# A change to a kernel

A Trainium2 kernel in raw Bass. Each change is traced through the code before it is run; then its result is given, and at the end why.

## The inputs

From the reference program:

~~~python
D_MODEL = 1024
BATCH = 1
SEQ = 512
DEPTH = 1
HEAD_DIM = 64
NSA_HEADS = 8
NSA_KV_GROUPS = 2
FOX_HEADS = 8
ROT_DIM = HEAD_DIM // 4
ROPE_THETA = 500000.0
CMP_BLOCK = 32
CMP_STRIDE = 16
SEL_BLOCK = 64
N_SEL = 8
WINDOW = 512
Q_BLOCK = 128
N_EXPERTS = 32
TOP_K = 4
D_FF = D_MODEL
SWIGLU_ALPHA = 1.702
SWIGLU_LIMIT = 7.0
MOE_BLOCK = 128
NORM_EPS = 1e-6
NEG = -1e30
FORCE_BONUS = 1e4
NSA_Q = NSA_HEADS * HEAD_DIM
NSA_KV = NSA_KV_GROUPS * HEAD_DIM
NSA_GATE = NSA_HEADS * 3
FOX_W = FOX_HEADS * HEAD_DIM
IN_SIZES = [NSA_Q, NSA_KV, NSA_KV, NSA_KV, NSA_KV, NSA_KV, NSA_KV, NSA_GATE, FOX_W, FOX_W, FOX_W, FOX_HEADS, D_MODEL, D_MODEL]
IN_COLS = sum(IN_SIZES)
IN_SPLITS = [int(v) for v in np.cumsum(IN_SIZES)[:-1]]
kernel_name = 'hybrid_nsa_fox_moe_block'
_drawn_inputs = setup_inputs
def setup_inputs(seed: int = 0) -> dict:
    key = jax.random.key(seed)
    ks = jax.random.split(key, 20)
    L, D, E, F = DEPTH, D_MODEL, N_EXPERTS, D_FF
    nrm = lambda k, shape: jax.random.normal(k, shape, jnp.float32)
    return {
        'x': nrm(ks[0], (BATCH, SEQ, D)),
        'positions': jax.random.randint(ks[1], (BATCH, 1), 0, 1024, jnp.int32) + jnp.arange(SEQ, dtype=jnp.int32)[None, :],
        'norm1_g': 1.0 + 0.02 * nrm(ks[2], (L, D)),
        'w_in': nrm(ks[3], (L, D, IN_COLS)) * D ** -0.5,
        'cmp_pos_emb': 0.1 * nrm(ks[4], (L, 2, CMP_BLOCK, HEAD_DIM)),
        'cmp_w1': nrm(ks[5], (L, 2, CMP_BLOCK * HEAD_DIM, HEAD_DIM)) * (CMP_BLOCK * HEAD_DIM) ** -0.5,
        'cmp_w2': nrm(ks[6], (L, 2, HEAD_DIM, HEAD_DIM)) * HEAD_DIM ** -0.5,
        'fox_f_bias': 2.0 + 0.5 * nrm(ks[7], (L, FOX_HEADS)),
        'w_proj_nsa': nrm(ks[8], (L, NSA_Q, D)) * NSA_Q ** -0.5,
        'w_proj_fox': nrm(ks[9], (L, FOX_W, D)) * FOX_W ** -0.5,
        'w_out': nrm(ks[10], (L, D, D)) * D ** -0.5,
        'norm2_g': 1.0 + 0.02 * nrm(ks[11], (L, D)),
        'router_w': nrm(ks[12], (L, D, E)) * D ** -0.5,
        'router_b': 0.01 * nrm(ks[13], (L, E)),
        'expert_w1': nrm(ks[14], (L, E, D, 2 * F)) * D ** -0.5,
        'expert_b1': 0.01 * nrm(ks[15], (L, E, 2 * F)),
        'expert_w2': nrm(ks[16], (L, E, F, D)) * F ** -0.5,
        'expert_b2': 0.01 * nrm(ks[17], (L, E, D)),
        'norm_f_g': 1.0 + 0.02 * nrm(ks[18], (D,)),
    }
def setup_inputs(seed=0):
    import zlib
    import numpy as np
    out = dict(_drawn_inputs(seed))
    spreads = {}
    factors = {'expert_b1': 8.0, 'expert_b2': 8.0, 'norm_f_g': 2.908}
    for name, (base, spread) in spreads.items():
        noise = np.random.default_rng([zlib.crc32(name.encode()), seed]).standard_normal(out[name].shape)
        drawn = base * np.exp(spread * noise) if base else spread * noise
        out[name] = __import__('jax').numpy.asarray(drawn.astype(out[name].dtype))
    for name, factor in factors.items():
        out[name] = (out[name] * factor).astype(out[name].dtype)
    return out
~~~

## The kernel

This version passes the check below. Parts that the changes do not touch are left out, as marked.

~~~python
from contextlib import ExitStack
import numpy as np
import concourse.bass as bass
from concourse import mybir
F32 = mybir.dt.float32
BF16 = mybir.dt.bfloat16
F16 = mybir.dt.float16
I32 = mybir.dt.int32
ALU = mybir.AluOpType
ACT = mybir.ActivationFunctionType
AX = mybir.AxisListType
P = 128
S = 512
D = 1024
NT = S // P
NK = D // P
DH = 64
NH = 8
G = 2
HPG = NH // G
CB, CS = 32, 16
NC = (S - CB) // CS + 1
ROT = DH // 4
E = 32
TOPK = 4
F = D
TG = 32
NG = 3
CAP = NG * TG
# ... lines 30 to 35 left out
EARLY, FIRST = NT - 1, 2 * TG
HOT_PARTS = {EARLY - 1: ((0, 4), (4, E)), EARLY: ((0, 4), (4, 16), (16, E))}
# ... lines 38 to 45 left out
N_VW = P + NH * 3 + NH
NCP = 32
P_OFF = {3: 0, 2: 512, 0: 896, 1: 1024}
P_LEN = 1280
# ... lines 50 to 60 left out
    def link(self, ins):
        ins.then_inc(self.sem, 1)
        self.n += 1
        self.eng.wait_ge(self.sem, self.turn + self.n)
    def enter(self, i, per):
        self.turn, self.first, self.per = i * per, self.n, per
# ... lines 67 to 81 left out
        self.bank = dict(names)
        self.at = {}
# ... lines 84 to 104 left out
def hybrid_block(nc, x, positions, norm1_g, w_in, cmp_pos_emb, cmp_w1, cmp_w2, fox_f_bias, w_proj_nsa,
                 w_proj_fox, w_out, norm2_g, router_w, router_b, expert_w1, expert_b1, expert_w2,
                 expert_b2, norm_f_g, rope_freqs, out):
    with ExitStack() as ctx:
        def sb(name, shape, dt=F32):
            return ctx.enter_context(nc.sbuf_tensor(name, shape, dt))
        def sem(name):
            return ctx.enter_context(nc.semaphore(name))
# ... lines 113 to 117 left out
        ring = sb("ring", [P, 12, 2048])
# ... lines 119 to 135 left out
        w_fox = staged(0, 3, NK, P)
        xs = sb("xs", [P, NT, D])
# ... lines 138 to 143 stand in the diff
        oT_nsa = sb("oT_nsa", [P, PAIRS, S])
        oT_fox = sb("oT_fox", [P, PAIRS, S])
        kT_sel_all = sb("kT_sel", [P, G, S])
        kT_win_all = sb("kT_win", [P, G, S])
# ... lines 148 to 154 left out
        def decay_of(h, t):
            w = P * (t + 1)
            if h == 0:
                return decay_hi[:, P_OFF[t]:P_OFF[t] + w]
            return decay_hi[:, P_LEN:P_LEN + w] if t == 1 else decay_lo[:, P_OFF[t]:P_OFF[t] + w]
# ... lines 160 to 175 stand in the diff
        v_cmp = sb("v_cmp", [G * NCP, P])
        gates = sb("gates", [P, NH * 3, NT])
        g1 = sb("g1", [P, NK])
        f_bias = sb("f_bias", [P, NH])
# ... lines 180 to 191 left out
        ps = ctx.enter_context(nc.psum_tensor("ps", [P, 8, 512], F32))
# ... lines 193 to 201 left out
        small_loaded = sem("small_loaded")
        pos_loaded = sem("pos_loaded")
        w_kv_loaded = sem("w_kv_loaded")
        w_small_loaded = sem("w_small_loaded")
        w_cmp_loaded = sem("w_cmp_loaded")
# ... lines 207 to 221 left out
        x_normed = sem("x_normed")
# ... lines 223 to 249 left out
        pT_hi_ready = sem("pT_hi_ready")
        decay_of_ready = sem("decay_of_ready")
# ... lines 252 to 259 stand in the diff
        qk_f = qk[:, :, :].rearrange("p a s -> p (a s)")
        gate_sig = [qk[:, 2 * b:2 * b + 2, :] for b in range(2)]
        b_rows = pT_f[:, 0:UP_B + DOWN_B]
# ... lines 263 to 269 stand in the diff
        w_r = v_sel[:, :, :].rearrange("p a b -> p (a b)")[:, 0:NK * E].rearrange("p (c e) -> p c e", c=NK)
        rt = [kk[:, g, :].rearrange("p (a t e) -> p a t e", a=4, t=NT) for kk in (kT_sel_all, kT_win_all) for g in range(G)]
# ... lines 272 to 274 left out
        value = v_sel[:, :, :].rearrange("p a b -> p (a b)")[:, NK * E:2 * NK * E].bitcast(F16).rearrange(
# ... lines 276 to 280 left out
        earlier, ones = (v_win[:, n, :].bitcast(F16)[:, 0:P] for n in range(2))
# ... lines 282 to 285 left out
        ss2, rs2, tmp3, tmp4, n_over, r_sum = (small2[:, 96 + 4 * n:100 + 4 * n] for n in range(6))
# ... lines 287 to 292 left out
        now_x, now_half, now_quarter = ([idx[:, 3 * E + 2 * n + b:3 * E + 2 * n + b + 1] for b in range(2)] for n in range(3))
        half_of, quarter_of = v_win[:, 3, 108:109], v_win[:, 3, 109:110]
        extra = v_fox[0:1, 3, :].bitcast(I32)
# ... lines 296 to 302 stand in the diff
            return [v[:, 1024 * n:1024 * n + 1024] for n in range(v.shape[1] // 1024)]
        oTn_f = oT_nsa[:, :, :].rearrange("p a s -> p (a s)")
# ... lines 305 to 310 left out
        yb = [v[:, 0:768] for v in halves(hT_f[:, 2048:4096])]
# ... lines 312 to 315 left out
        idx_q = pc_f[:, 0:NG * E].bitcast(I32).rearrange("p (e g) -> p e g", g=NG)
# ... lines 317 to 322 left out
        HC, HC_FIRST, FIRST_X, SLOTS_AT, SECOND_X = 0, 3, 2, 6, 7
# ... lines 324 to 332 left out
        def table_of(e, end):
            return ps[0:CAP, 0 if end <= HOT_PARTS[EARLY][0][1] else 1, 4 * e:4 * end].rearrange("p (e v) -> p e v", v=4)
# ... lines 335 to 337 left out
        def bias_of(e, first, n):
            col = b_cols[:, first:first + n].rearrange("p (k e) -> p k e", e=E)
            return col[:, :, e:e + 1] if isinstance(e, int) else col[:, :, bass.ds(e, 1)]
        now_b = cmp_one[:, :, :, :].rearrange("p a b c -> p (a b c)")
        up_now, down_now = (now_b[:, 32 * n:32 * n + w // TG].unsqueeze(2) for n, w in enumerate((UP_B, DOWN_B)))
# ... lines 343 to 361 stand in the diff
        router_loaded = sem("router_loaded")
        mix_full = sem("mix_full")
        mix_sig = sem("mix_sig")
        mix_free = sem("mix_free")
        mix_used = sem("mix_used")
        out_full = sem("out_full")
# ... lines 368 to 377 left out
        x2_stored = sem("x2_stored")
        pos_full = sem("pos_full")
        hot_ready = sem("hot_ready")
        table_full = sem("table_full")
        rows_ready = sem("rows_ready")
        parts_taken = sem("parts_taken")
        bias_turned = sem("bias_turned")
# ... lines 385 to 389 left out
        table_stored, last_table_stored = sem("table_stored"), sem("last_table_stored")
        idx_ready = sem("idx_ready")
        slabs_loaded = [sem("slabs_loaded%d" % b) for b in range(6)]
# ... lines 393 to 398 stand in the diff
        count_taken = sem("count_taken")
        spread_full = sem("spread_full")
# ... lines 401 to 416 left out
        ov_pe = sem("ov_pe")
        ov_dve = sem("ov_dve")
        ov_act = sem("ov_act")
        ov_y = sem("ov_y")
# ... lines 421 to 430 left out
        def _(sp):
# ... lines 432 to 505 left out
            def load_mix(c, b):
                w, s = w_mix[b], w_mix_loaded[b]
                for a in range(G):
                    src = w_proj_nsa[0].rearrange("(a i d) n -> a d i n", a=G, d=DH)[a]
                    sp.dma_start(w["pn"][a * DH:(a + 1) * DH, :, :], src[:, :, bass.ds(P * c, P)]).then_inc(s, 16)
                src = w_proj_fox[0].rearrange("(k p) n -> p k n", p=P)
                sp.dma_start(w["pf"][:, :, :], src[:, :, bass.ds(P * c, P)]).then_inc(s, 16)
# ... lines 513 to 515 left out
            for q in range(4):
                rows = b_rows[TG * q:TG * q + TG, :]
                sp.dma_start(rows[:, 0:UP_B].rearrange("e (n m) -> e n m", n=2),
                             expert_b1[0].rearrange("e (n j m) -> j e n m", n=2, j=4)[q]).then_inc(b_loaded, 16)
                sp.dma_start(rows[:, UP_B:UP_B + 512], expert_b2[0][:, q % 2 * 512:q % 2 * 512 + 512]).then_inc(b_loaded, 16)
                sp.dma_start(rows[:, UP_B + 512:], expert_b2[0][:, 256 * q:256 * q + 256]).then_inc(b_loaded, 16)
# ... lines 522 to 526 left out
            sp.dma_start(g2, norm2_g[0].rearrange("(c p) -> p c", p=P), allow_slow_non_contiguous=True)\
# ... lines 528 to 547 stand in the diff
                sp.dma_start(x2_d[1 + t * P:1 + (t + 1) * P, :], xs[:, t, :]).then_inc(x2_stored, 16)
# ... lines 549 to 584 stand in the diff
                    load_pair(e, u)
            def load_w2(e):
                for u in range(2):
                    sp.wait_ge(w2_used, 4 * (e - 1) + 2 * u + 2)
                    load_pair(e, NK // 2 + u)
            def load_last_w2():
                for s in range(NK // 2):
# ... lines 592 to 603 stand in the diff
            with sp.Fori(0, MAX_EXTRA) as o:
                with sp.If(total > o):
                    e = sp.value_load(extra[0:1, bass.ds(o, 1)], min_val=0, max_val=E - 1)
                    sp.wait_ge(w2_used, 4 * E - 2)
                    sp.wait_ge(ov_act, 2 * o + 2)
                    sp.sem_inc(sp_took, 1)
                    for c in range(NK):
                        src = expert_w1[0].rearrange("e (p c) n -> e p c n", p=P)[bass.ds(e, 1), :, c, :]
                        sp.dma_start(ring[:, c, :], src.rearrange("e p n -> (e p) n")).then_inc(ov_w, 16)
                    for c in range(4):
                        src = expert_w2[0].rearrange("e (p s k) n -> e p s (k n)", p=P, k=2)[bass.ds(e, 1), :, c, :]
                        sp.dma_start(ring[:, NK + c, :], src.rearrange("e p n -> (e p) n")).then_inc(ov_w, 16)
                    sp.wait_ge(ov_y, 32 * o + 32)
                    sp.sem_inc(sp_took, 1)
            for b in range(2):
                sp.wait_ge(y_stored[b], 32 * E // 2)
            for t in range(NT):
                sp.dma_start(y_in[t][:, 0, :], x2_d[1 + t * P:1 + (t + 1) * P, :]).then_inc(rows_loaded[t], 16)
# ... lines 622 to 626 left out
        def _(pool):
# ... lines 628 to 699 left out
            for j in range(1, PAIRS):
# ... lines 701 to 707 stand in the diff
                step.link(pool.memset(quarter_at[TG * q:TG * q + TG, :], float(4 * S + q)))
# ... lines 709 to 729 left out
            for t in range(EARLY):
                rooted_power(t)
            def first_gather(n, end, rows):
                pool.indirect_dma_start(out=xg[0][0:end, :], out_offset=None, in_=table_d[0:rows, :],
# ... lines 734 to 740 stand in the diff
            pool.wait_ge(last_table_stored, 16)
# ... lines 742 to 746 left out
            def gathered(b):
                for g in range(NG):
                    pool.indirect_dma_start(out=xg_rows[b][:, 256 * g:256 * g + 256], out_offset=None, in_=table_quarter,
                                            in_offset=bass.IndirectOffsetOnAxis(ap=now_q[b][:, g:g + 1], axis=0),
                                            bounds_check=4 * S - 1, oob_is_err=False).then_inc(xg_loaded[b], 16)
# ... lines 752 to 755 left out
            def scattered(b, count, halves=True):
                if halves:
                    scattered_halves(b)
                pool.indirect_dma_start(out=x2_quarter, out_offset=bass.IndirectOffsetOnAxis(ap=now_quarter[b], axis=0),
                                        in_=yb[b][:, 512:768], in_offset=None, bounds_check=4 * (S + 1) - 1, oob_is_err=False,
                                        compute_op=ALU.add).then_inc(y_stored[b], 16)
                pool.wait_ge(y_stored[b], 32 * count)
            def scattered_halves(b):
                pool.indirect_dma_start(out=x2_half, out_offset=bass.IndirectOffsetOnAxis(ap=now_half[b], axis=0),
                                        in_=yb[b][:, 0:512], in_offset=None, bounds_check=2 * (S + 1) - 1, oob_is_err=False,
                                        compute_op=ALU.add).then_inc(y_stored[b], 16)
            pool.wait_ge(idx_ready, 3)
# ... lines 768 to 770 left out
            def block(e, b, more, count):
# ... lines 772 to 780 left out
                if not (isinstance(count, int) and count == 0):
                    take(y_ready, e)
                    now_scatter(e - 1, o)
# ... lines 784 to 791 stand in the diff
            block(E - 3, 1, True, E // 2 - 1)
# ... lines 793 to 805 left out
            pool.sem_inc(ov_over, 1)
            with pool.Fori(0, MAX_EXTRA) as o:
                with pool.If(total > o):
                    for b in range(2):
# ... lines 810 to 822 stand in the diff
        def _(act):
            def evacuated(fills, name, ops):
                b, n = fills(name)
                act.wait_ge(work_full[b], n + 1)
                for out_ap, at, *scale in ops:
                    src = at(work(b))
# ... lines 829 to 831 left out
            for t in range(NT):
                act.wait_ge(rows_loaded[t], 16)
                act.activation(xn[:, t, :], xs[:, t, :], ACT.Square, accum_out=ss1[:, t:t + 1]).then_inc(squares, 1)
            act.wait_ge(third_root, 1)
            act.activation(xn[:, 2, :], xs[:, 2, :], ACT.Copy, scale=rs1[:, 2:3]).then_inc(third_normed, 1)
            pre = PreFills()
            act.wait_ge(small_loaded, 16)
            for c in range(0, NK, 2):
                b, n = pre("hT%d" % c)
                act.wait_ge(work_full[b], n + 1)
                act.activation(hT[:, c, :], work(b), ACT.Copy, scale=g1[:, c:c + 1]).then_inc(work_free[b], 1)
# ... lines 843 to 878 left out
            def take_gates(c):
                take_gate(pre, c, 0, "gn%d" % c)
                take_gate(pre, c, 1, "gf%d" % c)
# ... lines 882 to 947 left out
            def fox(j, last):
# ... lines 949 to 957 left out
                else:
                    take_q(f, "fk", k_fox, 1.0)
                    act.sem_inc(fox_qk_ready, 1)
# ... lines 961 to 963 left out
            for c in range(NK):
                act.wait_ge(mix_used, c + 1)
                act.activation(gate_sig[c % 2], gate_raw[:, c, :, :], ACT.Sigmoid).then_inc(mix_sig, 1)
            act.wait_ge(mix_used, NK + 2)
            for u in range(2 * NT):
# ... lines 969 to 971 left out
                act.activation(junk, xs[:, t, half], ACT.Square, accum_out=ss_half[:, u:u + 1]).then_inc(squares, 1)
                act.wait_ge(x2T_full, u + 1)
                m = 4 if u < 2 * NT - 1 else 2
                act.activation(x2T[u % 2][:, 0:m, :], turned_x2(u, 0, m).rearrange("p (c m) -> p c m", c=m), ACT.Copy)\
# ... lines 976 to 985 stand in the diff
                act.wait_ge(gt_ready, e + 1)
                act.activation(sg_b, gt_b, ACT.Sigmoid, scale=ALPHA).then_inc(sg_ready, 1)
            def take_y(e, b, k):
# ... lines 989 to 995 stand in the diff
                ins.then_inc(y_ready, 1)
# ... lines 997 to 1007 left out
            for n, (cols, signal) in enumerate(((slice(0, 512), y_half_ready), (slice(512, 768), y_ready))):
                act.wait_ge(w2_used, 4 * E - 3 + n)
                act.activation(yb[1][:, cols], y_last[:, cols], ACT.Copy, scale=gate_y[:, n, E - 1:E]).then_inc(signal, 1)
            act.wait_ge(extra_ready, 1)
            total = act.value_load(extra[0:1, NX:NX + 1], min_val=0, max_val=MAX_EXTRA)
            act.sem_inc(ov_act, 2)
# ... lines 1014 to 1038 left out
        def _(pe):
# ... lines 1040 to 1359 left out
            def turn_first_x(n=0):
                first, end = ((0, FIRST), (FIRST, CAP))[n]
                w, to = end - first, (ps[:, FIRST_X, :], ps[:, SECOND_X, 256:512])[n]
                every = xg[0][first:end, :].rearrange("a (m c) -> a c m", c=NK)
                pe.wait_ge(xg_loaded[0], 16 * n + 16)
                for c in range(NK):
                    ins = pe.transpose(to[:, c * w:(c + 1) * w], every[:, c, :], ident[first:end, first:end])
                ins.then_inc(xT_full, 1)
            for u in range(2 * NT):
                t, n = u // 2, u % 2
# ... lines 1370 to 1376 stand in the diff
                    if u == 2 * NT - 1 and k == 0:
                        fill_table(EARLY - 1, 0)
# ... lines 1379 to 1386 left out
                    if u == 2 * EARLY and k == 6:
                        count_earlier(EARLY - 1)
                    if u == 2 * NT - 1 and k == 6:
# ... lines 1390 to 1411 stand in the diff
                for q in range(4):
                    at = c % 2 * D + (q % 2) * 512
                    ins = pe.matmul(ps[TG * q:TG * q + TG, bank, :], gT[b][:, q // 2, c, :], rows[:, at:at + 512],
                                    start=(c == 0 and bank == Y_BANK), stop=(c == NK - 1), tile_position=(0, TG * q),
# ... lines 1416 to 1450 left out
            def expert(e, b):
# ... lines 1452 to 1455 left out
                def used(c, ins):
                    ins.then_inc(w1_used, 1)
# ... lines 1458 to 1464 stand in the diff
                    if c == 0:
                        turn_x2(2 * NT - 1)
                    if c == 1:
                        route(2 * NT - 1)
                    if c == 3:
# ... lines 1470 to 1495 stand in the diff
                pe.wait_ge(b_last_ready, 2)
                for n, w in enumerate((512, 256)):
                    pe.matmul(ps[:, Y_LAST + n, 0:w], ident[:, :], b_last[n], start=True, stop=False, skip_group_check=True)
# ... lines 1499 to 1511 left out
            with pe.Fori(0, MAX_EXTRA) as o:
                with pe.If(total > o):
# ... lines 1514 to 1518 left out
                    ins.then_inc(ov_pe, 1)
                    pe.wait_ge(ov_now, 6 * o + 2)
                    spread_rows(4, 4, 2, ov_row[0:CAP, 0:2]).then_inc(ov_pe, 1)
                    pe.wait_ge(ov_xg, 16 * o + 16)
                    *_, ins = turned_x(0)
# ... lines 1524 to 1530 stand in the diff
        @block.vector
        def _(dve):
            step = Steps(dve, dve_step)
            def take(semaphore, value):
                dve.wait_ge(semaphore, value)
                dve.sem_inc(dve_took, 1)
# ... lines 1537 to 1744 left out
            def spread_up(e, at):
                dve.tensor_copy(up_now, bias_of(e, 0, UP_B)).then_inc(up_taken, 1)
                dve.wait_ge(up_taken, at + 1)
                dve.transpose(blocks(b_up), up_now.broadcast_to([P, UP_B // TG, TG])).then_inc(b_up_ready, 1)
            def spread_down(e, at):
                dve.tensor_copy(down_now, bias_of(e, UP_B, DOWN_B)).then_inc(down_taken, 1)
                dve.wait_ge(down_taken, at + 1)
                dve.transpose(blocks(b_down), down_now.broadcast_to([P, DOWN_B // TG, TG])).then_inc(b_down_ready, 1)
            def turn_bias(c):
                if c == 2:
                    dve.wait_ge(b_loaded, 16 * 12)
                    dve.transpose(blocks(b_cols), blocks(b_rows)).then_inc(bias_turned, 1)
                elif c == 4:
                    dve.wait_ge(bias_turned, 1)
                    spread_up(0, 0)
            for c in range(NK):
                b = c % 2
                take(mix_sig, c + 1)
# ... lines 1763 to 1769 stand in the diff
            dve.wait_ge(consts2, 4)
            def add_x(u):
                t, n = u // 2, u % 2
                dve.wait_ge(out_full, u + 1)
                sl = xs[:, t, n * 512:(n + 1) * 512]
                dve.tensor_tensor(sl, sl, ps[:, u, :], ALU.add).then_inc(x2_ready, 1)
# ... lines 1776 to 1781 left out
            def refined(t):
# ... lines 1783 to 1786 left out
                dve.tensor_tensor(rs2[:, one], tmp3[:, one], tmp4[:, one], ALU.mult).then_inc(rs2_ready, 1)
# ... lines 1788 to 1829 left out
            def mark(t, part):
                first, end = HOT_PARTS[t][part] if t in HOT_PARTS else (0, E)
                wide = [P, end - first, CAP]
                dve.tensor_tensor(one_hot[:, first:end, :], slot_no.unsqueeze(1).broadcast_to(wide),
                                  placed_at[:, t, first:end].unsqueeze(2).broadcast_to(wide), ALU.is_equal).then_inc(hot_ready, 1)
            def take_first(n):
                some = slice(*((0, FIRST), (FIRST, CAP))[n])
                dve.wait_ge(table_full, (EARLY, EARLY + 2)[n])
                dve.tensor_scalar(idx_x[some, n:n + 1], table_of(0, 1)[some, :, 0], -1.0, float(S), ALU.mult, ALU.add).then_inc(idx_ready, 1)
            def take_first_x(n):
                groups = slice(*((0, FIRST // TG), (FIRST // TG, NG))[n])
                wide = [P, NK, groups.stop - groups.start, TG]
                src = (ps[:, FIRST_X, :], ps[:, SECOND_X, 256:512])[n]
                dve.wait_ge(xT_full, n + 1)
# ... lines 1844 to 1852 stand in the diff
                yield dve.scalar_tensor_tensor(to, to, 1.0 / PIECE, parts[0], ALU.mult, ALU.add)
# ... lines 1854 to 1866 stand in the diff
                for n, ins in enumerate(joined(row_of[:, 1, :], [split[:, :, v] for v in range(1, 4)])):
                    if n:
                        ins.then_inc(rows_ready, 1)
                    else:
                        step.link(ins)
            add_x(0)
            add_x(1)
            for t in range(NT):
# ... lines 1875 to 1887 left out
                if t:
                    dve.wait_ge(table_full, HOT_FIRST[t])
# ... lines 1890 to 1892 left out
                if t == EARLY - 1:
# ... lines 1894 to 1897 left out
                    mark(t, 1)
# ... lines 1899 to 1909 stand in the diff
                dve.tensor_scalar(to_quarter, quarters_, 4.0, quarter_of, ALU.mult, ALU.add).then_inc(signal, 1)
            def after_first():
                dve.wait_ge(table_full, NT + 5)
                at = [ps[:, SLOTS_AT, E * n:E * (n + 1)] for n in range(4)]
                slot_rows(idx_half, idx_quarter, at[0], at[2], idx_ready)
                for n in range(2):
                    dve.tensor_copy(gate_y[:, n, :], at[2 * n + 1]).then_inc(idx_ready, 1)
# ... lines 1917 to 1940 left out
            def take_x(e, b, landed):
                dve.wait_ge(xg_loaded[b], landed)
                dve.transpose(xT[b], by_chunk(xg_rows[b])).then_inc(xg_taken, 1)
                dve.wait_ge(xg_taken, e)
                dve.tensor_tensor(xT[b], xT[b], g2k.unsqueeze(1).unsqueeze(3).broadcast_to([P, NG, NK, TG]), ALU.mult)\
                   .then_inc(xT_ready, 1)
# ... lines 1947 to 1954 left out
            def expert(e, b, landed):
# ... lines 1956 to 1965 left out
                dve.sem_inc(hc_free, 1)
# ... lines 1967 to 1979 left out
            def spread_last():
                dve.tensor_copy(now_b[:, 64:64 + DOWN_B // TG].unsqueeze(2), bias_of(E - 1, UP_B, DOWN_B)).then_inc(down_taken, 1)
                dve.wait_ge(down_taken, E - 1)
                for n, blocks_ in enumerate((slice(0, 16), slice(16, 24))):
                    dve.transpose(blocks(b_last[n]), now_b[:, 64 + blocks_.start:64 + blocks_.stop].unsqueeze(2).broadcast_to(
# ... lines 1985 to 1994 stand in the diff
            with dve.Fori(0, E // 2 - 1) as i:
                for b, e, landed in ((1, 2 * i + 1, gather * i + gather + 32), (0, 2 * i + 2, gather * i + 2 * gather)):
# ... lines 1997 to 2004 left out
            with dve.Fori(0, MAX_EXTRA) as o:
                with dve.If(total > o):
# ... lines 2007 to 2012 left out
                    dve.tensor_scalar(ov_at, placed_at[:, :, bass.ds(e, 1)].rearrange("p t a -> p (t a)"),
                                      ov_s[:, bass.ds(o, 1)], None, ALU.subtract).then_inc(ov_part, 1)
# ... lines 2015 to 2101 left out
~~~

## The check

Each version is built for the chip and then run in the instruction-level simulator with its race detector on. The run must end, and the outputs must be finite and agree with the reference within bounds. A version can fail by a data race, a semaphore race, a deadlock, NaN or inf, wrong values, a read of memory that it has not written, or a refusal by the build. The simulator fills memory that was never written with NaN and refuses most reads of bytes that still belong to an earlier tile. The race detector takes semaphore waits and drains, with what follows from them, as order. Queue order serves between TensorE's matmuls and transposes, except in the row-tile case below; on another engine it does not order a compute instruction's write after an earlier compute instruction's read, whatever the distance. It also counts as data races, when nothing orders them, two engines on one PSUM bank and 32-partition quadrant, reads included; two matmuls from different row tiles of one tiling mode into one bank and quadrant; and two Pool instructions in which different Q7 cores both read or both write the same 16 partitions, the cores being counted from each operand's start partition. A wait on an engine's compute instruction covers its earlier compute instructions. Most reads of SBUF or PSUM bytes last written under another tensor's name are refused, padding included.

## Change 1, to the kernel above

~~~diff
--- before.py
+++ after.py
@@ -138,6 +138,7 @@
         hT = sb("hT", [P, NK, S])
         mixT = sb("mixT", [P, NK, S])
         mix_f = mixT[:, :, :].rearrange("p a b -> p (a b)")
+        mix_t = mix_f.rearrange("p (t k m) -> p t k m", t=NT, k=NK)
         probs = mix_f[:, 0:2 * P_LEN].rearrange("p (a b) -> p a b", a=2)
         ropeT = mix_f[:, 2 * P_LEN:2 * P_LEN + S]
         xn = mix_f.rearrange("p (t d) -> p t d", t=NT)
@@ -160,16 +161,16 @@
         def causal(h, t):
             return mask[:, S - P * (t + 1):S]
         v_fox = sb("v_fox", [P, NT, P])
-        pT = sb("pT", [P, 2, P_LEN])
-        pT_f = pT[:, :, :].rearrange("p a b -> p (a b)")
+        rope_pT = sb("rope_pT", [P, 2 * S + 2 * P_LEN])
+        rope_cos, rope_sin = (rope_pT[:, S * n:S * n + S] for n in range(2))
+        pT_f = rope_pT[:, 2 * S:]
+        pT = pT_f.rearrange("p (a b) -> p a b", a=2)
         kv_c = pT_f[:, 0:4 * S].rearrange("p (k g s) -> p k g s", k=2, g=G)
         pcT = sb("pcT", [P, S])
         pc = sb("pc", [P, NT, 2, NCP])
         mask = sb("mask", [P, S])
         cmp_neg = sb("cmp_neg", [P, NT, 2, NCP])
         cmp_one = sb("cmp_one", [P, NT, 2, NCP])
-        rope_cos = sb("rope_cos", [P, S])
-        rope_sin = sb("rope_sin", [P, S])
         ident = sb("ident", [P, P])
         swap = sb("swap", [P, P])
         kT_cmp = sb("kT_cmp", [P, G * NCP])
@@ -252,8 +253,8 @@
         o_free = sem("o_free")
         fox_qk_ready = sem("fox_qk_ready")
         fox_v_ready = sem("fox_v_ready")
-        table_d = nc.dram_tensor("table", (S + 1, D), F32, kind="Internal").ap()
-        x2_d = nc.dram_tensor("x2", (S + 1 + CAP, D), F32, kind="Internal").ap()
+        table_d = nc.dram_tensor("table", (S, D), F32, kind="Internal").ap()
+        x2_d = nc.dram_tensor("x2", (S + 1, D), F32, kind="Internal").ap()
         w_mix = [{"pn": staged(1024 * b, PAIRS, P), "pf": staged(1024 * b + 512, PAIRS, P)} for b in range(2)]
         w_o = [stage[:, 4096 + D * k:4096 + D * (k + 1)] for k in range(NK)]
         hT_f = hT[:, :, :].rearrange("p a s -> p (a s)")
@@ -263,7 +264,7 @@
         b_cols = pT_f[:, UP_B + DOWN_B:2 * (UP_B + DOWN_B)]
         b_down = pT_f[:, 0:DOWN_B]
         b_last = [pT_f[:, DOWN_B:DOWN_B + 512], pcT[:, 0:256]]
-        xn2 = hT_f.rearrange("p (t d) -> p t d", t=NT)
+        xn2 = hT_f[:, 0:2 * D].rearrange("p (t d) -> p t d", t=2)
         x2T = [oT_fox[:, b, :].rearrange("p (c m) -> p c m", c=4) for b in range(2)]
         junk = oT_nsa[:, 3, :]
         one_hot = qk_f[:, 0:E * CAP // 2].bitcast(F16).rearrange("p (e s) -> p e s", e=E)
@@ -296,7 +297,6 @@
         row_of, row_pad = v_fox[0:CAP, 0, 0:2 * E].rearrange("p (v e) -> p v e", v=2), v_fox[0:CAP, 0, 2 * E:3 * E]
         gate_y = v_fox[:, 1, 0:2 * E].rearrange("p (n e) -> p n e", n=2)
         split = v_fox[0:CAP, 2, :].rearrange("p (e v) -> p e v", v=4)
-        zero_sb = hT_f[0:CAP, 3 * D:4 * D]
         ov = [mix_f[:, 1024 * n:1024 * n + NX * E].rearrange("p (o e) -> p o e", o=NX) for n in range(2)]
         ov_o, ov_e, ov_s = (cmp_neg[:, :, :, :].rearrange("p a b c -> p (a b c)")[:, NX * n:NX * n + NX] for n in range(3))
         def halves(v):
@@ -343,19 +343,20 @@
         def blocks(v):
             return v.rearrange("p (k m) -> p k m", m=TG)
         xs_f = xs[:, :, :].rearrange("p t d -> p (t d)")
-        RESIDUAL = 6
-        W1_FIRST, W1_SECOND, W1_LATER = (0, 1, 2, 3), (4, 5, 2, RESIDUAL), (4, 5, 2, 3)
+        W1_FIRST, W1_LATER = (0, 1, 2, 3), (4, 5, 2, 3)
         W2_SLOTS, W2_LAST = (0, 1), W1_LATER[0:2]
         def pair_slot(k):
-            return xs_f if k == RESIDUAL else ring[:, 2 * k:2 * k + 2, :].rearrange("p c n -> p (c n)")
-        def w1_slots(e):
-            return {0: W1_FIRST, 1: W1_SECOND}.get(e, W1_LATER) if isinstance(e, int) else W1_LATER
+            return ring[:, 2 * k:2 * k + 2, :].rearrange("p c n -> p (c n)")
         def slab(k, h):
             return pair_slot(k)[:, 2048 * h:2048 * h + 2048]
         def last_load(s):
             return (last_loaded if s % 2 else slabs_loaded)[s // 2], 16
-        def up_slab(k, h, j):
-            return slab(k, h).rearrange("p (n j m) -> p n j m", n=2, j=4)[:, :, j, :]
+        def slabs_of(slots):
+            return [slab(k, h) for k in slots for h in range(2)]
+        def up_slab(rows, j):
+            return rows.rearrange("p (n j m) -> p n j m", n=2, j=4)[:, :, j, :]
+        FIRST_SLABS = slabs_of(W1_FIRST[0:2]) + [hT_f[:, 2 * D:4 * D], rope_pT[:, 0:2 * D], mix_f[:, 0:2 * D], xs_f[:, 0:2 * D]]
+        LONE = 4
         w_mix_loaded = [sem("w_mix_loaded%d" % b) for b in range(2)]
         w_o_loaded = sem("w_o_loaded")
         b_loaded = sem("b_loaded")
@@ -393,6 +394,7 @@
         w1_used = sem("w1_used")
         w2_used = sem("w2_used")
         now_ready = sem("now_ready")
+        lone_loaded = [(w_kv_loaded, 16), (w_small_loaded, 32), (w_cmp_loaded, 96), (small_loaded, 16)]
         xg_loaded = [sem("xg_loaded%d" % b) for b in range(2)]
         xT_full = sem("xT_full")
         xg_taken = sem("xg_taken")
@@ -528,20 +530,21 @@
               .then_inc(router_loaded, 16)
             sp.dma_start(g2k, norm2_g[0].rearrange("(p c) -> p c", p=P)).then_inc(router_loaded, 16)
             sp.dma_start(r_bias, router_b[0:1, :].partition_broadcast(P)).then_inc(router_loaded, 16)
-            sp.dma_start(table_d[S:S + 1, :], zero_sb[0:1, :]).then_inc(table_stored, 16)
-            sp.dma_start(x2_d[S + 1:, :], zero_sb).then_inc(x2_stored, 16)
             def load_pair(e, u):
                 if u < NK // 2:
                     src = expert_w1[0].rearrange("e (p u c) n -> e p u (c n)", p=P, c=2)
                 else:
                     src = expert_w2[0].rearrange("e (p u c) n -> e p u (c n)", p=P, c=4)
                 at = u % (NK // 2)
-                slot = w1_slots(e)[u] if u < NK // 2 else W2_SLOTS[at]
+                slot = (W1_FIRST if isinstance(e, int) and e == 0 else W1_LATER)[u] if u < NK // 2 else W2_SLOTS[at]
                 src = src[bass.ds(e, 1), :, at, :] if not isinstance(e, int) else src[e:e + 1, :, at, :]
                 sp.dma_start(pair_slot(slot), src.rearrange("e p n -> (e p) n")).then_inc(slabs_loaded[u], 16)
+            def load_lone(c):
+                src = expert_w1[0].rearrange("e (p c) n -> e p c n", p=P)[0, :, c, :]
+                sp.dma_start(FIRST_SLABS[c], src).then_inc(lone_loaded[c - LONE][0], 16)
             def store_table(t):
                 sp.wait_ge(x_normed, NT + t)
-                sp.dma_start(table_d[t * P:(t + 1) * P, :], xn2[:, t, :]).then_inc(
+                sp.dma_start(table_d[t * P:(t + 1) * P, :], xn2[:, t % 2, :]).then_inc(
                     table_stored if t < EARLY else last_table_stored, 16)
             def store_x2(t):
                 sp.wait_ge(x2_ready, 2 * t + 2)
@@ -549,36 +552,30 @@
             b, n = Fills(N_FOX_LAST, FOX_LAST)("gf")
             sp.wait_ge(work_full[b], n + 1)
             load_pair(0, 0)
+            load_lone(4)
+            sp.wait_ge(bias_turned, 1)
+            load_lone(5)
             sp.wait_ge(mix_sig, NK)
-            for u in range(1, 3):
-                load_pair(0, u)
+            load_pair(0, 1)
+            load_pair(1, 2)
             sp.wait_ge(mix_full, NK)
-            load_pair(0, 3)
-            for t in range(NT - 1):
+            load_pair(1, 3)
+            for t in range(EARLY):
                 store_x2(t)
                 store_table(t)
+                if t == 1:
+                    sp.wait_ge(out_full, 4)
+                    load_lone(6)
+                    sp.wait_ge(x2_stored, 16 * 2)
+                    load_lone(7)
             sp.wait_ge(out_full, 2 * NT)
-            for u in range(2):
-                sp.wait_ge(slabs_loaded[u], 16)
             load_pair(1, 0)
-            store_table(NT - 1)
-            store_x2(NT - 1)
+            store_table(EARLY)
+            store_x2(EARLY)
             load_pair(1, 1)
-            sp.wait_ge(x2_stored, 16 * (NT + 1))
-            sp.wait_ge(slabs_loaded[3], 16)
-            sp.wait_ge(xg_loaded[0], 32)
-            load_pair(1, 3)
             for u in range(2):
                 sp.wait_ge(w1_used, 2 * u + 2)
                 load_pair(0, NK // 2 + u)
-            sp.wait_ge(w1_used, 6)
-            load_pair(1, 2)
-            sp.wait_ge(w1_used, 8)
-            sp.wait_ge(slabs_loaded[3], 32)
-            load_pair(2, 3)
-            for u in range(3):
-                sp.wait_ge(w1_used, NK + 2 * u + 2)
-                load_pair(2, u)
             def load_w1(e):
                 for u in range(NK // 2):
                     sp.wait_ge(w1_used, NK * (e - 1) + 2 * u + 2)
@@ -592,12 +589,13 @@
                     src = expert_w2[0].rearrange("e (p s c) n -> e p s (c n)", p=P, c=2)[E - 1:E, :, s, :]
                     sp.wait_ge(w1_used, NK * (E - 1) + s // 2 * 2 + 2)
                     sp.dma_start(slab(W2_LAST[s // 2], s % 2), src.rearrange("e p n -> (e p) n")).then_inc(*last_load(s))
+            load_w1(2)
             load_w2(1)
             with sp.Fori(2, E - 1) as e:
                 load_w1(e + 1)
                 load_w2(e)
             load_last_w2()
-            sp.wait_ge(x2_stored, 16 * (NT + 1))
+            sp.wait_ge(x2_stored, 16 * NT)
             sp.dma_start(gf_b, norm_f_g.unsqueeze(0).partition_broadcast(P)).then_inc(pos_loaded, 16)
             sp.wait_ge(extra_ready, 1)
             total = sp.value_load(extra[0:1, NX:NX + 1], min_val=0, max_val=MAX_EXTRA)
@@ -701,7 +699,6 @@
                 take(max_ready, 4 * PAIRS + 2 * j)
                 decays(j)
             pool.wait_ge(mix_used, 1)
-            step.link(pool.memset(zero_sb, 0.0))
             for q in range(4):
                 step.link(pool.memset(half_of[TG * q:TG * q + TG, :], float(2 * (S + 1) + q % 2)))
                 step.link(pool.memset(quarter_of[TG * q:TG * q + TG, :], float(4 * (S + 1) + q)))
@@ -734,7 +731,7 @@
                                         in_offset=bass.IndirectOffsetOnAxis(ap=idx_x[0:end, n:n + 1], axis=0),
                                         bounds_check=rows - 1, oob_is_err=False).then_inc(xg_loaded[0], 16)
             pool.wait_ge(idx_ready, 1)
-            pool.wait_ge(table_stored, 16 * NT)
+            pool.wait_ge(table_stored, 16 * EARLY)
             first_gather(0, FIRST, EARLY * P)
             rooted_power(EARLY)
             pool.wait_ge(idx_ready, 2)
@@ -784,8 +781,8 @@
                     take(now_y_ready, 2 * e)
                     scattered(o, count)
             block(0, 0, True, 0)
-            pool.wait_ge(x2_stored, 16 * (NT + 1))
-            pool.wait_ge(idx_ready, 7)
+            pool.wait_ge(x2_stored, 16 * NT)
+            pool.wait_ge(idx_ready, 8)
             with pool.Fori(0, E // 2 - 2) as i:
                 block(2 * i + 1, 1, True, i + 1)
                 block(2 * i + 2, 0, True, i + 1)
@@ -810,13 +807,16 @@
                         pool.wait_ge(y_stored[b], 32 * E // 2)
                     take(ov_now, 6 * o + 6)
                     pool.indirect_dma_start(out=xg[0][0:CAP, :], out_offset=None, in_=table_d,
-                                            in_offset=bass.IndirectOffsetOnAxis(ap=now_x[0][0:CAP, :], axis=0))\
+                                            in_offset=bass.IndirectOffsetOnAxis(ap=now_x[0][0:CAP, :], axis=0),
+                                            bounds_check=S - 1, oob_is_err=False)\
                         .then_inc(ov_xg, 16)
                     take(ov_act, 2 * o + 4)
                     pool.indirect_dma_start(out=x2_half, out_offset=bass.IndirectOffsetOnAxis(ap=now_half[0], axis=0),
-                                            in_=yb[0][:, 0:512], in_offset=None, compute_op=ALU.add).then_inc(ov_y, 16)
+                                            in_=yb[0][:, 0:512], in_offset=None, bounds_check=2 * (S + 1) - 1, oob_is_err=False,
+                                            compute_op=ALU.add).then_inc(ov_y, 16)
                     pool.indirect_dma_start(out=x2_quarter, out_offset=bass.IndirectOffsetOnAxis(ap=now_quarter[0], axis=0),
-                                            in_=yb[0][:, 512:768], in_offset=None, compute_op=ALU.add).then_inc(ov_y, 16)
+                                            in_=yb[0][:, 512:768], in_offset=None, bounds_check=4 * (S + 1) - 1, oob_is_err=False,
+                                            compute_op=ALU.add).then_inc(ov_y, 16)
                     take(ov_y, 32 * o + 32)
                     pool.sem_inc(ov_over, 1)
         @block.scalar
@@ -976,10 +976,9 @@
                    .then_inc(x2T_ready, 1)
                 if n:
                     act.wait_ge(rs2_ready, t + 1)
-                    if t == NT - 1:
-                        act.wait_ge(table_stored, 16 * NT)
-                        act.wait_ge(x2_stored, 16 * NT)
-                    act.activation(xn2[:, t, :], xs[:, t, :], ACT.Copy, scale=rs2[:, t:t + 1]).then_inc(x_normed, 1)
+                    if t >= 2:
+                        act.wait_ge(table_stored, 16 * 2)
+                    act.activation(xn2[:, t % 2, :], xs[:, t, :], ACT.Copy, scale=rs2[:, t:t + 1]).then_inc(x_normed, 1)
                     act.wait_ge(shifted, t + 1)
                     act.activation(expd[:, t, :], expd[:, t, :], ACT.Exp).then_inc(expd_ready, 1)
             def sigmoid(e):
@@ -989,7 +988,7 @@
                 act.wait_ge(y_summed, e + 1)
                 if not (isinstance(k, int) and k == 0):
                     act.wait_ge(y_stored[b], 32 * k)
-                act.wait_ge(idx_ready, 7)
+                act.wait_ge(idx_ready, 8)
                 for n, cols in enumerate((slice(0, 512), slice(512, 768))):
                     gate = gate_y[:, n, e:e + 1] if isinstance(e, int) else gate_y[:, n, bass.ds(e, 1)]
                     ins = act.activation(yb[b][:, cols], b_down[:, cols], ACT.Copy, scale=gate)
@@ -1370,7 +1369,7 @@
                 for k in range(NK):
                     if u == 0:
                         pe.wait_ge(mix_used, 2 + k + 1)
-                    ins = pe.matmul(ps[:, u, :], mixT[:, k, t * P:(t + 1) * P], w_o[k][:, n * 512:(n + 1) * 512],
+                    ins = pe.matmul(ps[:, u, :], mix_t[:, t, k, :], w_o[k][:, n * 512:(n + 1) * 512],
                                     start=(k == 0), stop=(k == NK - 1))
                     if k == NK - 1:
                         ins.then_inc(out_full, 1)
@@ -1390,22 +1389,24 @@
                         turn_first_x()
                     if u == 2 * NT - 1 and k == 7:
                         fill_table(EARLY - 1, 1)
-            def spread_slots():
+            def spread_slots(n):
+                first, end = ((0, HOT_PARTS[EARLY][0][1]), (HOT_PARTS[EARLY][0][1], E))[n]
+                pe.wait_ge(parts_taken, n + 1)
                 for g in range(NG):
                     for q in range(4):
-                        ins = pe.matmul(ps[TG * q:TG * q + TG, SECOND_X, g * E:(g + 1) * E],
-                                        ident[0:CAP, TG * g:TG * g + TG], split[:, :, 0], start=True, stop=True,
+                        ins = pe.matmul(ps[TG * q:TG * q + TG, SECOND_X, g * E + first:g * E + end],
+                                        ident[0:CAP, TG * g:TG * g + TG], split[:, first:end, 0], start=True, stop=True,
                                         tile_position=(0, TG * q))
                 ins.then_inc(spread_full, 1)
             def wide(c):
                 return c.rearrange("p (n m) -> p n m", n=2)
-            def up(b, slots, loaded, used, hc=HC, groups=range(NG)):
+            def up(b, slabs, loaded, used, hc=HC, groups=range(NG)):
                 for c in range(NK):
                     loaded(c)
                     for g in groups:
                         for j in range(4):
                             ins = pe.matmul(wide(ps[TG * j:TG * j + TG, hc + g, :]), xT[b][:, g, c, :],
-                                            up_slab(slots[c // 2], c % 2, j),
+                                            up_slab(slabs[c], j),
                                             start=(c == 0), stop=(c == NK - 1), tile_position=(0, TG * j))
                     used(c, ins)
             def down_halves(b, c, rows, bank=Y_BANK):
@@ -1458,7 +1459,8 @@
                     if isinstance(e, int) and e == 1 and c == NK // 2:
                         spread_rows(SLOTS_AT, 0, 2 * E, row_of.rearrange("p v e -> p (v e)")).then_inc(table_full, 1)
                 pe.wait_ge(xT_ready, e + 2)
-                up(b, w1_slots(e), lambda c: pe.wait_ge(slabs_loaded[c // 2], 16 * e + 16) if c % 2 == 0 else None, used)
+                up(b, slabs_of(W1_LATER),
+                   lambda c: pe.wait_ge(slabs_loaded[c // 2], 16 * e + (16 if c < LONE else 0)) if c % 2 == 0 else None, used)
                 second(e - 1, 1 - b)
             def first_expert():
                 def between(c, ins):
@@ -1470,26 +1472,33 @@
                         count_earlier(EARLY)
                     if 4 <= c <= 6:
                         fill_table(EARLY, c - 4)
+                    if c == 5:
+                        spread_slots(0)
                     if c == 6:
                         turn_first_x(1)
                 def used(c, ins):
                     ins.then_inc(w1_used, 1)
                     if c == 1:
-                        pe.wait_ge(parts_taken, 1)
-                        spread_slots()
+                        spread_slots(1)
                     if c == 4:
                         fill_gates()
+                def first_loaded(c):
+                    if c >= LONE:
+                        loaded, value = lone_loaded[c - LONE]
+                        pe.wait_ge(loaded, value + 16)
+                    elif c % 2 == 0:
+                        pe.wait_ge(slabs_loaded[c // 2], 16)
                 pe.wait_ge(xT_ready, 1)
-                up(0, w1_slots(0), lambda c: pe.wait_ge(slabs_loaded[c // 2], 16) if c % 2 == 0 else None, between,
+                up(0, FIRST_SLABS, first_loaded, between,
                    HC_FIRST, range(FIRST // TG))
                 pe.wait_ge(xT_ready, 2)
-                up(0, w1_slots(0), lambda c: None, used, HC_FIRST, range(FIRST // TG, NG))
+                up(0, FIRST_SLABS, lambda c: None, used, HC_FIRST, range(FIRST // TG, NG))
             def second(e, b):
                 pe.wait_ge(gT_ready, e + 1)
                 if not (isinstance(e, int) and e == 0):
                     pe.wait_ge(y_ready, e)
                 else:
-                    pe.wait_ge(idx_ready, 7)
+                    pe.wait_ge(idx_ready, 8)
                 down(b, W2_SLOTS, lambda s: pe.wait_ge(slabs_loaded[(NK + s) // 2], 16 * e + 16) if s % 2 == 0 else None,
                      lambda s, ins: ins.then_inc(w2_used, 1))
             def second_last(b):
@@ -1524,7 +1533,7 @@
                     ins.then_inc(ov_pe, 1)
                     pe.wait_ge(ov_dve, 4 * o + 1)
                     pe.wait_ge(ov_w, 192 * o + 192)
-                    up(0, W1_FIRST, lambda c: None, lambda c, ins: ins.then_inc(ov_pe, 1) if c == NK - 1 else None)
+                    up(0, slabs_of(W1_FIRST), lambda c: None, lambda c, ins: ins.then_inc(ov_pe, 1) if c == NK - 1 else None)
                     pe.wait_ge(ov_dve, 4 * o + 3)
                     down(0, (4, 5), lambda s: None, lambda s, ins: ins.then_inc(ov_pe, 1) if s == 3 else None)
                     pe.wait_ge(ov_act, 2 * o + 4)
@@ -1763,7 +1772,8 @@
                 dve.wait_ge(mix_full, c + 1)
                 dve.tensor_tensor(gate_sig[b], gate_sig[b], ps[:, 4 * b + 2:4 * b + 4, :], ALU.mult).then_inc(mix_free, 1)
                 dve.wait_ge(mix_free, c + 3)
-                dve.tensor_tensor(mixT[:, c, :], gate_sig[b][:, 0, :], gate_sig[b][:, 1, :], ALU.add).then_inc(mix_used, 1)
+                sig = [gate_sig[b][:, n, :].rearrange("p (t m) -> p t m", t=NT) for n in range(2)]
+                dve.tensor_tensor(mix_t[:, :, c, :], sig[0], sig[1], ALU.add).then_inc(mix_used, 1)
                 turn_bias(c)
             dve.wait_ge(router_loaded, 64)
             dve.tensor_tensor(w_r, w_r, g2.unsqueeze(2).broadcast_to([P, NK, E]), ALU.mult).then_inc(w_r_ready, 1)
@@ -1844,9 +1854,11 @@
                 dve.tensor_tensor(xT[0][:, groups, :, :].rearrange("p g c m -> p c g m"),
                                   src.rearrange("p (c g m) -> p c g m", c=NK, g=wide[2]),
                                   g2k.unsqueeze(2).unsqueeze(3).broadcast_to(wide), ALU.mult).then_inc(xT_ready, 1)
-            def take_quarters():
-                dve.wait_ge(spread_full, 1)
-                dve.tensor_scalar(idx_q.rearrange("p e g -> p g e"), ps[:, SECOND_X, 0:NG * E].rearrange("p (g e) -> p g e", g=NG),
+            def take_quarters(n):
+                some = slice(*((0, HOT_PARTS[EARLY][0][1]), (HOT_PARTS[EARLY][0][1], E))[n])
+                dve.wait_ge(spread_full, n + 1)
+                dve.tensor_scalar(idx_q.rearrange("p e g -> p g e")[:, :, some],
+                                  ps[:, SECOND_X, 0:NG * E].rearrange("p (g e) -> p g e", g=NG)[:, :, some],
                                   -4.0, quarter_at, ALU.mult, ALU.add).then_inc(idx_ready, 1)
             def joined(to, parts):
                 yield dve.scalar_tensor_tensor(to, parts[2], 1.0 / PIECE, parts[1], ALU.mult, ALU.add)
@@ -1854,13 +1866,13 @@
             def valid_row(to, v, pad):
                 yield dve.tensor_scalar(pad, v, 0.5, pad_of, ALU.is_lt, ALU.mult)
                 yield dve.tensor_tensor(to, pad, v, ALU.subtract)
-            def take_parts():
-                dve.wait_ge(table_full, NT + 3)
-                step.link(dve.tensor_copy(split[:, HOT_PARTS[EARLY][0][1]:, :], table_of(HOT_PARTS[EARLY][0][1], E)))
-                step.link(dve.tensor_copy(split[:, 0:HOT_PARTS[EARLY][0][1], :], table_of(0, HOT_PARTS[EARLY][0][1])))
-                dve.sem_inc(parts_taken, 1)
+            def take_parts(n):
+                first, end = ((0, HOT_PARTS[EARLY][0][1]), (HOT_PARTS[EARLY][0][1], E))[n]
+                dve.wait_ge(table_full, NT + (1, 3)[n])
+                dve.tensor_copy(split[:, first:end, :], table_of(first, end)).then_inc(parts_taken, 1)
             def take_gates():
                 dve.wait_ge(table_full, NT + 4)
+                dve.wait_ge(parts_taken, 2)
                 step.link(dve.tensor_tensor(split[:, :, 1:4], split[:, :, 1:4], late_of(0, E), ALU.add))
                 for ins in valid_row(row_of[:, 0, :], split[:, :, 0], row_pad):
                     step.link(ins)
@@ -1899,11 +1911,13 @@
                     take_first_x(0)
                     add_x(2 * t + 3)
             take_first(1)
+            take_parts(0)
             mark(EARLY, 1)
             shift(EARLY)
             mark(EARLY, 2)
+            take_quarters(0)
             dve.tensor_copy(count, routed(EARLY, 2)).then_inc(count_taken, 1)
-            take_parts()
+            take_parts(1)
             take_first_x(1)
             def slot_rows(to_half, to_quarter, halves_, quarters_, signal):
                 dve.tensor_scalar(to_half, halves_, 2.0, half_of, ALU.mult, ALU.add).then_inc(signal, 1)
@@ -1985,10 +1999,11 @@
                         [P, blocks_.stop - blocks_.start, TG])).then_inc(b_last_ready, 1)
             gather = 16 * NG
             weigh(EARLY)
-            take_quarters()
+            take_quarters(1)
+            take_x(1, 1, gather)
+            take_gates()
+            dve.wait_ge(w1_used, NK)
             count_extra()
-            take_gates()
-            take_x(1, 1, gather)
             expert(0, 0, None)
             spread_up(1, 1)
             after_first()
~~~

### Trace

1. Diff inventory, in order.
- `mix_t`: token-major view of mixT.
- `rope_pT` merges rope_cos, rope_sin and pT.
- `table_d` goes to S rows and `x2_d` to S+1.
- `xn2` shrinks to two slots; `zero_sb` is removed.
- `FIRST_SLABS`, `LONE = 4` and `lone_loaded` appear, so expert 0's chunks 4..7 land in hT, rope_pT, mixT and xs.
- The SP loading order is rewritten and several SP waits are removed.
- Pool: memset removed, `table_stored` wait 16*EARLY, `idx_ready` 8, bounds on the overflow gather and scatters.
- ACT: xn2 slot reuse waits on `table_stored` 32.
- PE: `mix_t` read, `spread_slots(n)` in two parts, slab lists instead of slot lists.
- DVE: mix store through `mix_t`; `take_quarters(n)` and `take_parts(n)` split; `count_extra` moved.

2. mix_t layout. DVE writes `mix_t[:, :, c, :]` as [P, 4, 128]; PE reads `mix_t[:, t, k, :]`. Element (t, k, m) sits at t*1024 + k*128 + m on both sides. Tokens t = 0, 1 occupy mix_f[0:2048], exactly `FIRST_SLABS[6]`. `load_lone(6)` follows `out_full` 4, the completion of u = 0..3, so those reads are done.

3. rope_pT. Its size is 1024 + 2560 = 3584 columns, equal to the three old tensors. With UP_B taken as 512 and DOWN_B as 768 (from the slices), b_rows is pT_f[0:1280]. Slab 5 covers cos, sin and pT_f[0:1024]. Does the load overwrite b_rows before its transpose? `sp.wait_ge(bias_turned, 1)` follows that transpose. b_down overlaps the slab too; the printed calls put `expert(0, 0, None)` after `dve.wait_ge(w1_used, NK)`, when PE has finished the slab. Where `spread_down(0, ...)` is called is left out.

4. Slabs 4 and 7. hT_f[2048:4096] is loaded after the last gf projection; yb shares it but is written after `y_summed`, behind expert 0. xs tokens 0 and 1 are overwritten after `x2_stored` 32, and `store_table(1)` before it waited for ACT's last normalisation of t = 1. ACT's earlier waits on `x2T_full` cover the PE transposes.

5. Removed zero rows. `table_stored` now counts three early stores, 48 = 16*EARLY; `x2_stored` counts four, 64. An absent slot gives table index S, above `bounds_check=S - 1`, so it is skipped. Scatter rows from S+1 on are skipped likewise. Stale xg rows in those slots are never scattered.

6. xn2 reuse. t = 2 waits for `table_stored` 32; only stores 0 and 1 can have incremented then, since store 2 needs this very activation. t = 3 writes slot 1, whose store is among those two. No cycle arises, because SP issues both stores before waiting on anything later.

7. idx_ready. take_first gives 1 and 2, take_quarters(0) 3, take_quarters(1) 4, after_first 5..8. Pool's wait for 3 precedes `block(0, ...)`, and part 0 holds experts 0..3; the wait for 8 precedes the loop. All increments come from DVE in order, so the new total agrees.

8. slabs_loaded values. For u = 2, 3 the first load is expert 1's, and PE waits 16*e = 16 there, which agrees. For u = 0, 1, expert 0's load gives 16 and expert 1's gives 32; PE waits `slabs_loaded[c // 2], 16` in `first_loaded`.

9. Removed waits, for u = 0. Before, SP ran `sp.wait_ge(slabs_loaded[u], 16)` for both u ahead of `load_pair(1, 0)`. Now SP issues `load_pair(0, 0)` after gf, later waits on `bias_turned`, `mix_sig`, `mix_full`, `x2_ready`, `x_normed`, `out_full` and `x2_stored`, and then issues `load_pair(1, 0)`. Does any of those imply that load (0, 0) has landed? Its only signal is `slabs_loaded[0]`, and among the printed lines its first waiter is PE in `first_expert`. That stands after the matmul that raises `out_full` to 8, so `out_full` does not carry it. `x2_stored` 32 belongs to other DMAs; the Trainium skill's DMA page says that completion is not FIFO per issuing engine.

10. Consequence. Both loads may be in flight with 16 increments each on one semaphore. The same page warns that when two DMAs in flight share a semaphore, a wait can pass on the later one's early engine completions. PE's `slabs_loaded[0] >= 16` can be met by a mixture, such as 10 from (0, 0) and 6 from (1, 0), while slot 0 is incomplete. `load_pair(1, 1)` repeats it on `slabs_loaded[1]`: `store_table(EARLY)` and `store_x2(EARLY)` in between wait on `x_normed` and `x2_ready` only. This is a semaphore race.

11. Later loads. `load_w1(2)` waits on w1_used 10, 12, 14 and 16, reached only after PE waited for expert 1's slabs, so the fault is confined to u = 0, 1. The four lone semaphores each gain one DMA; their earlier totals 16, 32, 96 and 16 rest on lines left out.

12. PSUM bank 7. `spread_slots(0)` at c = 5 writes SECOND_X; DVE's `take_quarters(0)` reads it after `spread_full` 1. At c = 6 PE runs `turn_first_x(1)`, writing `ps[:, SECOND_X, 256:512]` in the same bank on all quadrants. Is that held until DVE has read? Its printed wait is `xg_loaded[0]` 32, whose gather needs `idx_ready` 2 and the last table store, not `idx_ready` 3. `fill_table`'s body is left out; `mark(EARLY, 2)`, which feeds it, precedes `take_quarters(0)`. In the printed lines the read and the write are unordered, a bank conflict as well.

13. Second pass. `spread_slots(1)` waits for `parts_taken` 2, after `take_quarters(0)` on DVE, and `xT_ready` 2 covers `take_first_x(1)`. `count_extra` writes mix_f after w1_used 8, so slab 6 is no longer read.

14. Weighing. Two faults stand: the ambiguous `slabs_loaded` wait and the bank 7 conflict. Expert 1's load is issued at `out_full` 8 and PE meets the ambiguous wait at the start of `first_expert`, before c = 6 is reached. The forecast is a semaphore race first, with the data race on bank 7 as the alternative.

Verdict before the run: it fails with a semaphore race (chance of passing: 10 in 100).

### Result

The version failed with a data race.

~~~text
PsumBankConflict: PSUM bank conflict (core 0): PE WRITE(ps) and the earlier DVE READ(ps) both use PSUM bank 7, partitions 0-31, and nothing orders them: the earlier instruction is DVE instruction #611 and engine PE is only synchronized with DVE instructions through #610.
Prior Instruction I-5264 : DVE TensorScalarPtr wait:S[spread_full]>=1 out=[dt.int32@pc_set:[[256, 128], [1, 3], [3, 4]]] in=[dt.float32@ps_set+3584:[[4096, 128], [32, 3], [1, 4]], -4, dt.float32@pc_set+104:[[256, 128], [1, 1]]] op0=AluOpType.mult reverse0=False op1=AluOpType.add reverse1=False apply_transpose=False is_tensor_scalar_addr=False is_scalar_tensor_tensor=False is_tensor_tensor_scan=False negate_second_output=False  update:S[idx_ready]++1
Current Instruction I-2955 :  PE Matmult wait:S[xg_loaded0]>=32 out=[dt.float32@ps_set+3840:[[4096, 128], [1, 32]]] in=[dt.float32@ident_set+8256:[[128, 32], [1, 32]], dt.float32@oT_nsa_set+131072:[[2048, 32], [8, 128]]] start_tensor_calc=True stop_tensor_calc=True is_transpose=True tile_size=(32, 128) tile_position=(64, 0) 
~~~

## Trying a fix

Step 12 found it: DVE #611 is `take_quarters(0)`, reading bank 7; the PE write is `turn_first_x(1)` on `xg_loaded0` 32, synchronized only through #610. PE needs `idx_ready` 3 first. The shared `slabs_loaded` counts of steps 9 and 10 are mended too, by restoring SP's waits.

~~~diff
--- before.py
+++ after.py
@@ -570,4 +570,6 @@
                     load_lone(7)
             sp.wait_ge(out_full, 2 * NT)
+            for u in range(2):
+                sp.wait_ge(slabs_loaded[u], 16)
             load_pair(1, 0)
             store_table(EARLY)
@@ -1476,4 +1478,5 @@
                         spread_slots(0)
                     if c == 6:
+                        pe.wait_ge(idx_ready, 3)
                         turn_first_x(1)
                 def used(c, ins):
~~~

The third `idx_ready` increment is `take_quarters(0)`, whose `spread_full` 1 PE raised at c = 5, and `mark(EARLY, 2)` stands before it, so no cycle is visible. SP waits for loads issued much earlier, so it cannot stall for good, and expert 1's increments then follow expert 0's. The remaining risk is a fault after c = 6 that the first one hid, in the reused buffers or `lone_loaded` totals that rest on left-out lines. Chance of passing: 77 in 100.

The patched version passed the check.

The pass bears out the bank 7 cause; the patched version was not run on a chip. Waiting for `idx_ready` 3 cures the fault. By the message PE was already synchronized with DVE through #610, and so with `mark(EARLY, 2)`; the only overlap that the wait removes is the one with the quarter read, which was the fault. No run tested the SP hunk alone. "The shared `slabs_loaded` counts of steps 9 and 10 are mended too" takes a fault for granted: the wait for `x2_stored` 32 likely covers both loads already, which would make those waits redundant.

## Why change 1 failed

The columns are disjoint, but the rule goes by bank and quadrant: the check states it, and the Trainium skill's PSUM page measures `PSUM_COLLISION` for a TensorE write against a VectorE read even on disjoint columns. By that page, if the two overlap in time on a chip, the colliding read mostly returns wrong data. Before the change, the single `spread_slots()` ran at c = 1 of the second pass, behind `xT_ready` 2.

The trace in hindsight. Step 12 named the exact pair, then step 14 ranked it second behind a semaphore race that steps 9 and 10 likely got wrong. Step 9 dismissed the store's signal: "`x2_stored` 32 belongs to other DMAs". The DMA page's caution concerns a later DMA on fewer engines. It also says that the semaphore increment is a strongly ordered write that lands after every earlier write from that SDMA engine. Loads (0, 0) and (0, 1) and the x2 stores each have 128 rows, so likely 16 engines each, and SP issues both loads first. `sp.wait_ge(x2_stored, 16 * 2)` before `load_lone(7)`, and hence before `load_pair(1, 0)`, thus likely covers both loads, increments included. The patched run does not decide this: the patched version waits for both loads directly. Step 14 should have put the bank 7 conflict first, and the forecast would have been a data race.

To carry over. When a PSUM hand-off is split and its first part moves earlier, look for every access by another engine to that bank and quadrant, reads included and whatever the columns, between the new place and the old one, and check that a wait orders it against each moved access. Before calling two DMAs on one semaphore unordered, see whether a wait by the second's issuer for the full count of a later DMA of the first's queue, on the same 16 engines, already covers the first.
